# A change to a kernel

A Trainium2 kernel in Tile. Each change is traced through the code before it is run; then its result is given, and at the end why.

## The inputs

From the reference program:

~~~python
D_MODEL = 1024
BATCH = 1
SEQ = 256
DEPTH = 1
N_MEM = 256
EPS = 1e-6
S5_WIDTH = D_MODEL // 2
S5_GROUP = 16
S5_GROUPS = S5_WIDTH // S5_GROUP
S5_STATE = 64
DT_MIN = 1e-3
DT_MAX = 1e-1
M_WIDTH = D_MODEL // 2
M_HEADS = 4
M_HEAD_DIM = M_WIDTH // M_HEADS
M_CONV = 4
M_CHUNK = 128
X_HEADS = 4
X_HEAD_DIM = D_MODEL // X_HEADS
D_FF = ((8 * D_MODEL // 3 + 255) // 256) * 256
FFN_CONV = 3
IN_WIDTHS = (S5_WIDTH, M_WIDTH, M_WIDTH, M_WIDTH, M_WIDTH, M_HEADS, M_HEADS, 2 * D_MODEL)
IN_WIDTH = sum(IN_WIDTHS)
DEPTH_2 = 2
Q_BLOCK = 128
LN_EPS = 1e-5
RMS_EPS = 1e-5
N_BUCKETS = 32
MAX_DISTANCE = 2048
N_BIAS_COLS = 16
A_HEADS = 4
A_QK = 64
A_V = 128
B_PAIRS = ((128, 1), (512, 4), (2048, 16))
B_HEADS = 4
B_DIM = 64
C_HEADS = 8
C_KV_GROUPS = 2
C_DIM = 64
CMP_LEN = 32
CMP_STRIDE = 16
CMP_HIDDEN = 256
SLC_BLOCK = 64
SLC_TOP_N = 16
SLC_Q_CHUNK = 32
WIN_SIZE = 512
D_HEADS = 8
D_Q_LORA = 384
D_KV_LORA = 256
D_NOPE = 64
D_ROPE = 32
D_V = 64
ROPE_THETA = 10000.0
CONV_W = 3
def setup_inputs(seed=0):
    out = dict(first_inputs(seed))
    for name, value in second_inputs(seed + 1).items():
        if name != "x":
            out[name + "_2"] = value
    return out
def setup_inputs(seed=0):
    import zlib
    import numpy as np
    out = dict(_drawn_inputs(seed))
    spreads = {}
    factors = {'s5_lam_re': 64.0,
     's5_lam_im': 41.72,
     's5_b_re': 60.504,
     's5_b_im': 59.528,
     's5_c_re': 58.384,
     's5_c_im': 59.496,
     's5_log_dt': 43.184,
     's5_b_glu': 8.0,
     'm_conv_b': 8.0,
     'm_b_i': 8.0,
     'm_norm_g': 4.997,
     'b_gate': 8.0,
     'x_norm_g': 8.0,
     'mem_norm_g': 8.0,
     'f_norm_g': 3.629,
     'f_conv_b': 7.372,
     'ev_lambda_2': 3.395,
     'ev_subln_2': 8.0,
     'od_cmp_pe_2': 8.0,
     'od_q_norm_2': 8.0,
     'od_kv_norm_2': 8.0,
     'ffn_conv_b_2': 8.0}
    for name, (base, spread) in spreads.items():
        noise = np.random.default_rng([zlib.crc32(name.encode()), seed]).standard_normal(out[name].shape)
        drawn = base * np.exp(spread * noise) if base else spread * noise
        out[name] = jnp.asarray(drawn.astype(out[name].dtype))
    for name, factor in factors.items():
        out[name] = (out[name] * factor).astype(out[name].dtype)
    return out
~~~

## The kernel

This version passes the check below. Parts that the changes do not touch are left out, as marked.

~~~python
import itertools
import math
from contextlib import ExitStack
import numpy as np
import concourse.bacc as bacc
import concourse.bass as bass
import concourse.tile as tile
from concourse import mybir
from concourse.bass_utils import run_bass_kernel_spmd
F32 = mybir.dt.float32
F32R = mybir.dt.float32r
AF = mybir.ActivationFunctionType
# ... lines 13 to 16 left out
P = 128
S = 256
# ... lines 19 to 21 left out
ECOR = math.e / E32 - 1.0
# ... lines 23 to 78 left out
def chunked(w, C, cols=None, rows=None):
# ... lines 80 to 84 left out
    K, N = w.shape
    kt = K // P
    return np.ascontiguousarray(
        w.reshape(kt, P, N // C, C).transpose(2, 1, 0, 3).reshape(N // C, P, kt * C))
# ... lines 89 to 91 left out
def fcols(m):
    m = np.asarray(m)
    t, n = m.shape
    return np.ascontiguousarray(m.reshape(t, n // P, P).transpose(2, 1, 0).reshape(P, -1))
class Pack:
    def __init__(self):
        self.parts, self.off, self.n = [], {}, 0
    def add(self, name, arr):
        arr = np.asarray(arr)
        full = np.zeros((P, arr.shape[1]), np.float32)
        full[: arr.shape[0]] = arr
        self.off[name] = (self.n, arr.shape[1])
        self.n += arr.shape[1]
# ... lines 105 to 107 left out
def host_arrays(i):
# ... lines 109 to 115 left out
    A["w_fm"] = chunked(np.concatenate([w_in[:, :1536], w_in[:, 2568:]], axis=1), P)
# ... lines 117 to 154 left out
    pk.add("b_gate", fcol(g["b_gate"]))
# ... lines 156 to 172 left out
    pe_.add("ll", np.concatenate([gp(g["s5_lam_re"][0]), gp(g["s5_lam_im"][0])], axis=1))
    pe_.add("ldt", gp(np.repeat(g["s5_log_dt"][0][:, None], 64, axis=1)))
    A["early"] = pe_.array()
    ps = Pack()
# ... lines 177 to 188 left out
    cs, sn = np.cos(ang).T, np.sin(ang).T
    c32 = np.concatenate([cs, cs])
    s32 = np.concatenate([-sn, sn])
# ... lines 192 to 194 left out
    po.add("ts", np.concatenate([np.zeros_like(s32)] * 2 + [s32] * 2))
# ... lines 196 to 228 left out
def _program(ctx, tc, nc, a, offs, dump):
    V, ACT, G, PE = nc.vector, nc.scalar, nc.gpsimd, nc.tensor
    off_c, off_s, off_o, off_e = offs
    pool = lambda st, name, bufs, **k: st.enter_context(tc.tile_pool(name=name, bufs=bufs, **k))
    cp = pool(ctx, "cp", 1)
    xp = pool(ctx, "xp", 2)
    hp = pool(ctx, "hp", 1)
    wr = pool(ctx, "wr", 4)
    wh, wl = pool(ctx, "wh", 3), pool(ctx, "wl", 3)
    wp = {"hi": itertools.cycle([wh]), "lo": itertools.cycle([wl])}
    tp = pool(ctx, "tp", 2)
    sm = pool(ctx, "sm", 4)
    dr = pool(ctx, "dr", 1, space=DRAM)
    pg = pool(ctx, "pg", 3, space=PSUM)
    pa = pool(ctx, "pa", 4, space=PSUM)
    pm = pool(ctx, "pm", 1, space=PSUM)
    cnt = [0]
    def T(pl, shape, tag, dt=F32, **k):
        cnt[0] += 1
        return pl.tile(list(shape), dt, tag=tag, name="%s_%d" % (tag, cnt[0]), **k)
    mult, add, sub = ALU.mult, ALU.add, ALU.subtract
    stt = V.scalar_tensor_tensor
    tt = V.tensor_tensor
    ts = V.tensor_scalar
    act = ACT.activation
    mm = PE.matmul
    x = T(xp, [P, 8, S], "x")
    consts = T(cp, [P, a["consts"].shape[1]], "consts")
    C = {k: consts[:, o:o + n] for k, (o, n) in off_c.items()}
    ident = C["ident"]
    ones = T(cp, [P, P], "ones")
    G.memset(ones, 1.0)
    mhalf = T(cp, [P, 8], "mhalf")
    G.memset(mhalf, -0.5)
    zcol = T(cp, [P, 1], "zcol")
    G.memset(zcol, 0.0)
    ebase = T(cp, [P, 16], "ebase")
# ... lines 266 to 279 stand in the diff
        src = src[:, c0:src.shape[-1] if c1 is None else c1]
        n = src.shape[-1]
        with tc.high_priority(WPRI):
            raw = T(wr, [P, n], "raw")
            nc.sync.dma_start(raw, src)
            hi, lo = [T(next(wp[s]), [P, n], s, F32R) for s in ("hi", "lo")]
            ACT.copy(hi, raw)
            tt(lo, raw, hi, op=sub)
        return hi, lo
    def fm_mm(ps, w, kt, cw, c0, xh, xl, start=True, stop=True, skip=False):
        hi, lo = w
        for k in range(kt):
            o = k * cw + c0
            mm(ps, hi[:, o:o + P], xh[:, k, :], start=start and k == 0, stop=False, skip_group_check=skip)
            mm(ps, hi[:, o:o + P], xl[:, k, :], start=False, stop=False, skip_group_check=skip)
            mm(ps, lo[:, o:o + P], xh[:, k, :], start=False, stop=stop and k == kt - 1, skip_group_check=skip)
    def tm_mm(ps, w, ks, cw, tok, xh, xl, start=True, stop=True, skip=False):
        hi, lo = w
        t = slice(tok * P, tok * P + P)
        for j, k in enumerate(ks):
            wsl = slice(j * cw, (j + 1) * cw)
            mm(ps, xh[:, k, t], hi[:, wsl], start=start and j == 0, stop=False, skip_group_check=skip)
            mm(ps, xh[:, k, t], lo[:, wsl], start=False, stop=False, skip_group_check=skip)
            mm(ps, xl[:, k, t], hi[:, wsl], start=False, stop=stop and j == len(ks) - 1, skip_group_check=skip)
    class Two:
        def __init__(self, *tiles):
            self.tiles = tiles
        def __getitem__(self, ix):
            return self.tiles[ix[1]][ix[0], ix[2]]
    def gemm_pairs(name, pairs, kt, xh, xl, evac, cw=P, single=None, raw=None, join=False, ahead=None, ring=None,
                   joint=None):
        for j, pr in enumerate(pairs):
            early_ = 0 if raw is None else min(2, raw["tiles"])
            apart = early_ == 1 or (single is not None and j == len(pairs) - 1)
            if early_ == 2:
                rps = raw["banks"](2)
                for n in range(2):
                    fm_mm(rps[n], wload(name, 2 * pr + n), kt, P, 0, raw["h"], raw["l"])
                evac(j, raw["fix"](rps))
                continue
            pl_, tag_ = next(ring) if ring and not apart else (pg, "g")
            ps = T(pl_, [P, 2, S], tag_) if not apart else None
            for n in range(2):
                nt = 2 * pr + n
                per = cw // P
                if n < early_:
                    rps = raw["banks"](1)
                    fm_mm(rps[0], wload(name, nt), kt, P, 0, raw["h"], raw["l"])
                    continue
                if nt % per == 0:
                    segs = [(k, min(8, kt - k)) for k in range(0, kt, 8)]
                    if ahead:
                        segs, ws = ahead.pop(0)
                    else:
                        ws = [wload(name, nt // per, k * cw, (k + m) * cw) for k, m in segs]
                if early_:
                    pn = T(pa, [P, S], "a")
                else:
                    pn = T(pg, [P, S], "g") if apart else ps[:, n, :]
                for (k, m), w in zip(segs, ws):
                    fm_mm(pn, w, m, cw, (nt % per) * P, xh[:, k:], xl[:, k:],
                          start=k == 0 and (apart or not join or n == 0), stop=k + m == kt, skip=join)
                if apart and not early_:
                    single(nt, pn)
            if early_:
                evac(j, Two(raw["fix"](rps)[:, 0, :], pn))
            elif not apart:
                evac(j, ps)
    def fm_joint(ps, w, ks, X, first, last):
        hi, lo = w
# ... lines 350 to 356 left out
    def gemm_joint(name, kt, X, joint, single, ring):
        xh, xl = X[:, :, 0, :], X[:, :, 1, :]
        for nt in range(8):
# ... lines 360 to 365 left out
            for ks in segs:
                w = wload(name, nt, ks[0] * P, (ks[-1] + 1) * P)
                if nt == 7:
                    fm_mm(pn, w, len(ks), P, 0, xh[:, ks[0]:], xl[:, ks[0]:], start=ks[0] == 0, stop=ks[-1] + 1 == kt)
# ... lines 370 to 383 left out
    def gemm_tm(name, ch, xh, xl, evac, cw=256):
        for j, c in enumerate(ch):
# ... lines 386 to 391 left out
            for k0 in range(0, 8, step):
                k1 = min(8, k0 + step)
                w = wload(name, c, cw * k0, cw * k1)
                for t in range(2):
                    tm_mm(pt[t], w, range(k0, k1), cw, t, xh, xl,
                          start=k0 == 0 and (t == 0 or cw > 256), stop=k1 == 8, skip=cw == 256)
            evac(j, ps if cw == 256 else pt)
    def col_sums(st, groups):
# ... lines 400 to 402 left out
        while any(todo):
            for c, lst in enumerate(todo):
# ... lines 405 to 408 left out
                for b in range(2):
                    mm(st[:, 2 * c + b:2 * c + b + 1], p[:, b * P:(b + 1) * P], ones[:, 0:1],
                       start=seen == 1 and b == 0, stop=seen == total and b == 1, skip_group_check=True)
    def pair_sums(pieces, st, col):
        for b in range(2):
            lst = [(p, n) for p, w in pieces for n in range(w)]
            for k, (p, n) in enumerate(lst):
                mm(st[:, col + b:col + b + 1], p[:, n, b * P:(b + 1) * P], ones[:, 0:1],
# ... lines 417 to 421 left out
    def folded(pairs, singles):
# ... lines 423 to 425 left out
        G.tensor_tensor(acc, pairs[0], pairs[1], op=add)
# ... lines 427 to 445 left out
    def row_bcast(cols, at=None):
# ... lines 447 to 450 left out
    def rstd_cols(st, n, d, eps, tag):
        ms = T(sm, [P, n], tag + "ms")
        act(ms, st, AF.Copy, scale=1.0 / d, bias=eps)
        r = T(sm, [P, n], tag + "r")
        G.tensor_tensor(r, ms, mhalf[:, :n], op=ALU.pow)
        return r
    def rms_cols(x, kt, eps, at=None):
        st = T(*(at or (pm,)), [P, 2], "g" if at else "m")
        col_sums(st, [folded(*squares(x, kt))])
        return rstd_cols(st, 2, kt * P, eps, "rms")
    def split(src, h, l, scale=None):
# ... lines 462 to 464 left out
        else:
            act(h, src, AF.Copy, scale=scale)
            stt(l, src, scale, h, op0=mult, op1=sub)
    def half(v, tag):
        h = T(cp, list(v.shape), tag)
        ts(h, v, 0.5, None, op0=mult)
        return h
    def raw_scaled(x, g, b, n):
        uh, ul = T(hp, [P, 8, n], "xh", F32R), T(hp, [P, 8, n], "xl", F32R)
        with tc.high_priority(LPRI):
            for c, v in zip(range(S, n), (g, b)):
                split(v, uh[:, :, c], ul[:, :, c])
            for k in range(8):
                act(uh[:, k, 0:S], x[:, k, :], AF.Copy, scale=g[:, k:k + 1])
                stt(ul[:, k, 0:S], x[:, k, :], g[:, k:k + 1], uh[:, k, 0:S], op0=mult, op1=sub)
        return dict(h=uh, l=ul, n=n)
    def rms_split(x, kt, g, eps, h, l, pl):
        with tc.high_priority(LPRI):
            r = rms_cols(x, kt, eps)
        raw = raw_scaled(x, g, None, S)
        with tc.high_priority(LPRI):
# ... lines 486 to 488 left out
            for k in range(kt):
                t = T(tp, [P, S], "sq", bufs=3)
                stt(t, x[:, k, :], g[:, k:k + 1], rs, op0=mult, op1=mult)
# ... lines 492 to 494 left out
            raw["tiles"] -= n
# ... lines 496 to 503 left out
        raw.update(fix=fix, banks=banks, tiles=NRMS)
        return raw
    def rms_defer(x, kt, g, eps, h, l, at=None):
        for k in range(kt):
            act(h[:, k, :], x[:, k, :], AF.Copy, scale=g[:, k:k + 1])
            stt(l[:, k, :], x[:, k, :], g[:, k:k + 1], h[:, k, :], op0=mult, op1=sub)
# ... lines 510 to 524 left out
    def act_split():
        return T(hp, [P, 8, S], "xh", F32R), T(hp, [P, 8, S], "xl", F32R)
    def ffn(norm, up, dn, cw, cb, both, evac):
        with tc.tile_pool(name="ff%d" % cnt[0], bufs=1) as fp:
# ... lines 529 to 532 left out
            def conv(ps, col):
                y = T(fp, [P, S], "cv", bufs=4)
                act(y, ps, AF.Identity, bias=cb[:, col:col + 1], scale=cw[:, 3 * col + 2:3 * col + 3])
                stt(y[:, 1:], ps[:, :S - 1], cw[:, 3 * col + 1:3 * col + 2], y[:, 1:], op0=mult, op1=add)
                stt(y[:, 2:], ps[:, :S - 2], cw[:, 3 * col:3 * col + 1], y[:, 2:], op0=mult, op1=add)
                return y
            def ev(n, ps):
                if both:
                    ya = conv(ps[:, 0, :], n)
                    yb = conv(ps[:, 1, :], NFF + n)
                    ge = T(fp, [P, S], "ge", bufs=2)
                    act(ge, ya, AF.Gelu_apprx_tanh)
                    tt(ge, ge, yb, op=mult)
                else:
                    yb = conv(ps[:, 1, :], n)
                    ge = T(fp, [P, S], "ge", bufs=2)
                    act(ge, yb, AF.Gelu_apprx_tanh)
                    tt(ge, ge, ps[:, 0, :], op=mult)
                split(ge, mh[:, n, :], ml[:, n, :])
            ring = itertools.cycle([(pa, "a")] * RA + [(pg, "g")] * RG) if RA else None
            gemm_pairs(up, range(NFF), 8, h, l, ev, raw=raw, ring=ring)
            gemm_joint(dn, NFF, mx, evac["joint"], evac["single"], ring)
    def residual(x, xn):
        def ev(j, ps):
            tt(xn[:, 2 * j:2 * j + 2, :], ps, x[:, 2 * j:2 * j + 2, :], op=add)
        def single(n, ps):
            with tc.high_priority(LPRI):
                tt(xn[:, n, :], ps, x[:, n, :], op=add)
        def joint(n, ps):
            tt(xn[:, n, :], ps[:, 0, :], x[:, n, :], op=add)
# ... lines 563 to 577 stand in the diff
        n, r = t16("n"), t16("r")
        rnd(n, th, 2.0 / math.pi)
        stt(r, n, -1.5703125, th, op0=mult, op1=add)
        stt(r, n, -4.837512969970703125e-4, r, op0=mult, op1=add)
        stt(r, n, -7.549789948768648e-8, r, op0=mult, op1=add)
        z, w = t16("z"), t16("w")
        cs, q2 = t2("cs"), t2("q2")
        cn, sn, cq, sq = cs[:, 0], cs[:, 1], q2[:, 0], q2[:, 1]
        tt(z, r, r, op=mult)
# ... lines 587 to 593 stand in the diff
        stt(cn, cn, 4.166664568298827e-2, z, op0=add, op1=mult)
        tt(cn, cn, z, op=mult)
        stt(cn, z, -0.5, cn, op0=mult, op1=add)
        ts(cn, cn, 1.0, None, op0=add)
# ... lines 598 to 604 stand in the diff
        pz = T(bp, [P, 2, 16, 5], "pz")
        G.memset(pz[:, 0, :, 0:1], 1.0)
        G.memset(pz[:, 1, :, 0:1], 0.0)
        def cmul(o, x_, y_, conj=False):
            sh = list(o.shape)
            n_ = len(sh) > 3 and sh[3] or 1
            u, v = [T(bp, sh, "cm%d_%d" % (n_, q_), bufs=2 if n_ == 1 else 1) for q_ in range(2)]
            tt(u, x_, y_, op=mult)
            tt(v, x_, y_[:, ::-1], op=mult)
            if conj:
                tt(o[:, 0], u[:, 0], u[:, 1], op=add)
                tt(o[:, 1], v[:, 1], v[:, 0], op=sub)
            else:
                tt(o[:, 0], u[:, 0], u[:, 1], op=sub)
                tt(o[:, 1], v[:, 0], v[:, 1], op=add)
        cmul(cs, cs, q2)
# ... lines 621 to 633 stand in the diff
        cmul(cz[:, :, :, 2], cz[:, :, :, 3], p1)
        cmul(cz[:, :, :, 0:2], cz[:, :, :, 2:4], sq2)
        cmul(pz[:, :, :, 3:5], pz[:, :, :, 1:3], sq2)
# ... lines 637 to 646 stand in the diff
        CR = T(bp, [P, 16, 5, 2, 16], "CR")
        CN = T(bp, [P, 16, 5, 2, 16], "CN")
        KS = T(bp, [P, 16, P], "KS")
        bt = [T(bp, [P, 2, 4, 4, 2, 16], "w4%d" % q) for q in range(2)]
        ST = T(bp, [P, 2, 16, 65], "ST")
        V.memset(ST[:, :, :, 0:1], 0.0)
        V.memset(CR, 0.0)
        G.memset(KS, 0.0)
        G.memset(CN, 0.0)
        for q in range(2):
            V.memset(bt[q], 0.0)
        return CR, CN, KS, bt, ST
    def s5_steps(bp, K5, U, prep, zero):
# ... lines 660 to 666 stand in the diff
        halves = [(g, slice(64 * g, 64 * g + 64)) for g in range(2)]
        def outer(xa, ya, xb, yb, nt, op):
            sh = [P, 8, nt, 16]
            m = [T(bp, sh, "so", bufs=2), T(bp, sh, "hs")]
            for t, x_, y_ in ((m[0], xa, ya), (m[1], xb, yb)):
                tt(t, bc(x_[:, :, :, None], sh), bc(y_[:, :, None, :], sh), op=mult)
            tt(m[0], m[0], m[1], op=op)
            return m[0]
        def inputs(b):
            s8 = slice(8 * b, 8 * b + 8)
            cr, ci, br, bi = cz[:, 0, s8], cz[:, 1, s8], b_re[:, s8, :], b_im[:, s8, :]
            pr, pi, xr, xi = pz[:, 0, s8], pz[:, 1, s8], c_re[:, s8, :], c_im[:, s8, :]
            m = outer(pr, xr, pi, xi, 5, sub)
            for g, hs in halves:
                ACT.copy(CR[hs, s8, :, g, :], m[hs])
            m = outer(pr, xi, pi, xr, 5, add)
            for g, hs in halves:
                ACT.copy(CN[hs, s8, :, g, :], m[hs])
            for r_, ops in enumerate(((cr, br, ci, bi, 4, sub), (cr, bi, ci, br, 4, add))):
                m = outer(*ops)
                for q in range(2):
                    for g, hs in halves:
                        act(bt[q][hs, r_, :, :, g, :], m[hs, 4 * q:4 * q + 4], AF.Copy, scale=1.0 - 2 * r_)
            for q4 in range(2):
                s4 = slice(8 * b + 4 * q4, 8 * b + 4 * q4 + 4)
                BR, BI = bt[q4][:, 0], bt[q4][:, 1]
                for src, dst in ((BR, VR), (BI, VI)):
                    tr = T(pa, [P, 4, P], "a")
                    for q in range(4):
                        PE.transpose(tr[:, q, :], src[:, q].rearrange("p t g h -> p (t g h)"), ident)
                    ACT.copy(dst[:, s4, :], tr)
# ... lines 698 to 708 left out
        def state():
# ... lines 710 to 715 left out
            for b in range(4):
                vp = T(pa, [P, 2, 4, 64], "a")
                for r_, W in enumerate((VR, VI)):
# ... lines 719 to 721 left out
        def combine(k, d0, n_):
            d = 1 << k
            dst = ST[:, :, :, d0:d0 + 2 * d * (n_ - 1) + 1:2 * d]
# ... lines 725 to 728 left out
            tt(t1, src, bc(ak[:, k, 0][:, None, :, None], sh), op=mult)
            tt(t2, src[:, ::-1], bc(ax[:, k][:, :, :, None], sh), op=mult)
            tt(dst, dst, t1, op=add)
            tt(dst, dst, t2, op=add)
# ... lines 733 to 739 left out
        def output():
            U2 = box["U2"]
            y = T(bp, [P, 4, S], "w40")
            Y4 = T(bp, [P, 4, 4, 64], "w41")
            for b in range(2):
                yp = T(pa, [P, 2, 4, 64], "a")
                for k in range(2 * b, 2 * b + 2):
                    for t in range(4):
                        for step in range(3):
                            for j in range(4):
                                jj = 4 * k + j
                                w = (KS[:, jj, 32 * t:32 * t + 32] if step == 0
                                     else (CR, CN)[step - 1][:, jj, t + 1].rearrange("p g h -> p (g h)"))
                                v = U2[:, jj, :] if step == 0 else ST[:, step - 1, jj, 0:64]
                                mm(yp[32 * j:32 * j + 32, k % 2, t, :], w, v, start=step == 0, stop=step == 2,
                                   skip_group_check=True)
                    Y = Y4[:, k]
                    stt(Y, U[:, k], C["s5_d"][:, k:k + 1], yp[:, k % 2], op0=mult, op1=add)
                    act(y[:, k, :].rearrange("p (c t) -> p t c", t=4), Y, AF.Gelu_apprx_tanh)
            dump("s5y", y)
            return y
        return inputs, state, scan, output
    def s5_glu(bp, b2, y):
        yx = T(bp, [P, 2, 4, S], "KS", F32R)
        ysh, ysl = yx[:, 0], yx[:, 1]
        bgl = half(C["b_glu"], "bglu")
        def ev(j_, ps):
            s2 = slice(2 * j_, 2 * j_ + 2)
            sg = T(b2, [P, 2, S], "msg", bufs=1)
            for q in range(2):
                act(sg[:, q], ps[:, q, :], AF.Tanh, bias=bgl[:, 2 * j_ + q:2 * j_ + q + 1], scale=0.5)
            stt(sg, sg, 1.0, y[:, s2, :], op0=add, op1=mult)
# ... lines 772 to 778 stand in the diff
        na = t8("na")
        stt(na, fg, -1.0, fg, op0=mult, op1=ALU.min)
        z = pexp(fl(na), [P, 8], "mz")
        s_, q_, p_ = T(bp, [P, 8], "ls"), T(bp, [P, 8], "lq"), T(bp, [P, 8], "lp")
        ts(s_, z, 2.0, None, op0=add)
        V.reciprocal(s_, s_)
        tt(s_, s_, z, op=mult)
        tt(q_, s_, s_, op=mult)
        ts(p_, q_, 1.0 / 13, 1.0 / 11, op0=mult, op1=add)
        for d in (9, 7, 5, 3, 1):
            tt(p_, p_, q_, op=mult)
            ts(p_, p_, 1.0 / d, None, op0=add)
        stt(p_, p_, 2.0, s_, op0=mult, op1=mult)
        lf = t8("lf")
        stt(lf, fg, 0.0, p_.rearrange("p (c h) -> p c h", c=2), op0=ALU.min, op1=sub)
        st = T(pm, [P, 16], "m")
        mm(st[:, 0:8], K5["tri"], fl(lf), start=True, stop=True)
        mm(st[:, 8:12], ones, lf[:, 0, :], start=True, stop=True)
        mm(st[0:4, 12:13], lf[:, 0, :], ones[:, 0:1], start=True, stop=True)
        bcum = t8("bcum")
        V.tensor_copy(fl(bcum), st[:, 0:8])
        w = t8("w_")
        tt(w, ig, bcum, op=sub)
        w0g = T(bp, [P, 4], "w0g")
        tt(w0g, st[:, 8:12], w[:, 0, :], op=add)
        g0 = T(bp, [4, 1], "g0")
        V.tensor_copy(g0, st[0:4, 12:13])
        wrow = T(pa, [4, 2, P], "a")
        for c in range(2):
            PE.transpose(wrow[:, c, :], w[:, c, :], ident)
        M = T(bp, [4, 2, P], "M")
        zr = T(bp, [4, P], "zr")
        V.memset(zr, 0.0)
        V.tensor_tensor_scan(M[:, 0, :], zr, wrow[:, 0, :], 0.0, op0=add, op1=ALU.max)
        mprev = T(bp, [4, 1], "mprev")
        tt(mprev, g0, M[:, 0, P - 1:P], op=add)
        V.tensor_tensor_scan(M[:, 1, :], zr, wrow[:, 1, :], mprev, op0=add, op1=ALU.max)
        mt = T(pm, [P, 2, 4], "m")
        for c in range(2):
            PE.transpose(mt[:, c, :], M[:, c, :], ident[0:4, 0:4])
# ... lines 819 to 824 stand in the diff
            mb = T(pa, [P, 2, P], "a")
            mm(mb.rearrange("p c t -> p (c t)"), bc(ident[0:4, h:h + 1], [4, P]),
               M.rearrange("p c t -> p (c t)"), start=True, stop=True)
            arg = T(b2, [P, 3, P], "arg", bufs=1)
            tt(arg[:, 0:3:2, :], mb, bc(K5["mpos"][:, None, :], [P, 2, P]), op=add)
            dm = T(b2, [P, 3, P], "dm")
            act(dm[:, 0, :], arg[:, 0, :], AF.Exp, bias=w[:, 0, h:h + 1], scale=-1.0)
            act(dm[:, 1, :], mb[:, 1, :], AF.Exp, bias=w0g[:, h:h + 1], scale=-1.0)
            act(dm[:, 2, :], arg[:, 2, :], AF.Exp, bias=w[:, 1, h:h + 1], scale=-1.0)
            sp = T(pa, [P, 3, P], "a")
            mm(sp[:, 0:2, :].rearrange("p c t -> p (c t)"), qk[:, 4 + h, 0:P], qk[:, h, :], start=True, stop=True)
            mm(sp[:, 2, :], qk[:, 4 + h, P:S], qk[:, h, P:S], start=True, stop=True)
            pT = T(b2, [P, 3, P], "pT")
            stt(pT, sp, 0.25 * P ** -0.5, dm, op0=mult, op1=mult)
            num = T(pa, [P, 2, 132], "a")
            mm(num[:, 0, :129], pT[:, 0, :], vm[:, 0, h, :129], start=True, stop=True)
            mm(num[:, 1, :129], pT[:, 1, :], vm[:, 0, h, :129], start=True, stop=False)
            mm(num[:, 1, :129], pT[:, 2, :], vm[:, 1, h, :129], start=False, stop=True)
            rd = T(sm, [P, 2], "mrd")
            act(rd, num[:, :, 128], AF.Abs)
            tt(rd, rd, em[:, :, h], op=ALU.max)
            V.reciprocal(rd, rd)
            for c in range(2):
                stt(hs[:, c, h, :], num[:, c, 0:P], rd[:, c:c + 1], og[:, c, h * P:(h + 1) * P], op0=mult, op1=mult)
                jk = T(b2, [P, P], "jk")
                act(jk, hs[:, c, h, :], AF.Square, accum_out=ssq[:, 4 * c + h:4 * c + h + 1])
        r = rstd_cols(ssq, 8, P, 1e-6, "mls")
        yx = T(xp, [P, 2, 4, S], "x", F32R)
        ymh, yml = yx[:, 0], yx[:, 1]
        for h in range(4):
            tr = T(pa, [P, S], "a")
            for c in range(2):
                hn = T(b2, [P, P], "hn")
                ts(hn, hs[:, c, h, :], r[:, 4 * c + h:4 * c + h + 1], None, op0=mult)
                PE.transpose(tr[:, c * P:(c + 1) * P], hn, ident)
            g = C["m_norm_g"][:, h:h + 1]
            act(ymh[:, h, :], tr, AF.Copy, scale=g)
            stt(yml[:, h, :], tr, g, ymh[:, h, :], op0=mult, op1=sub)
        return ymh, yml
# ... lines 864 to 868 left out
    def cross(ap_, x1):
# ... lines 870 to 872 left out
        ms_, mc_ = rms_defer(mem, 8, C["mem_norm_g"], 1e-6, memh, meml)
# ... lines 874 to 886 left out
        gemm_pairs("x_wk", range(4), 8, memh, meml, ev_k)
        gemm_tm("x_wv", range(4), memh, meml, ev_v)
        xh, xl = act_split()
        rs, _ = rms_defer(x1, 8, C["x_norm_g"], 1e-6, xh, xl)
        qh, ql = [T(ap_, [P, 8, S], "q" + s, F32R) for s in "hl"]
        oh, ol = T(ap_, [P, 8, S], "oh", F32R), T(ap_, [P, 8, S], "ol", F32R)
        def x_scores(h, ps):
# ... lines 894 to 904 left out
            ts(nm, nm, 1.0 / 16, None, op0=mult)
            p = T(ap_, [P, 2, S], "xp", bufs=2)
            den = T(sm, [P, 2], "xden")
            for t in range(2):
                act(p[:, t, :], sp[:, t, :], AF.Exp, bias=nm[:, t:t + 1], scale=1.0 / 16, accum_out=den[:, t:t + 1])
            V.reciprocal(den, den)
            for t in range(2):
                ts(p[:, t, :], p[:, t, :], den[:, t:t + 1], None, op0=mult)
# ... lines 913 to 925 left out
        held = []
# ... lines 927 to 930 left out
        gemm_pairs("x_wq", range(4), 8, xh, xl, ev)
        x_out(*held.pop(0))
        x2 = T(xp, [P, 8, S], "x")
        gemm_pairs("x_wo", range(4), 8, oh, ol, **residual(x1, x2))
        return x2
    def ln_stats(z):
        with tc.high_priority(LPRI):
            st = T(pm, [P, 4], "m")
            col_sums(st, [folded(*tiles(z, 8)), folded(*squares(z, 8))])
        return st
    def ln_rstd(st):
        nmu, mq = T(sm, [P, 2], "lnmu"), T(sm, [P, 2], "lnmq")
        act(nmu, st[:, 0:2], AF.Copy, scale=-1.0 / D)
        act(mq, st[:, 2:4], AF.Copy, scale=1.0 / D, bias=1e-5)
        var = T(sm, [P, 2], "lnv")
        G.tensor_tensor(var, nmu, nmu, op=mult)
        G.tensor_tensor(var, mq, var, op=sub)
        r = T(sm, [P, 2], "lnr")
        G.tensor_tensor(r, var, mhalf[:, :2], op=ALU.pow)
        return nmu, r
    def layer_norm(z, g, b, h, l, xn, pl, tr_="lnrow", tf="fx"):
        st = ln_stats(z)
        raw = raw_scaled(z, g, b, S + 2)
        with tc.high_priority(LPRI):
            nmu, r = ln_rstd(st)
            nr = T(sm, [P, 2], "lnn")
            G.tensor_tensor(nr, nmu, r, op=mult)
# ... lines 958 to 961 left out
            for k, w in ((0, 1), (1, 1), (2, 2), (4, 2), (6, 2)):
# ... lines 963 to 965 left out
                for n in range(w):
                    c = k + n
                    act(f[:, n, :], rn, AF.Identity, scale=g[:, c:c + 1], bias=b[:, c:c + 1])
                    stt(u[:, n, :], z[:, c, :], g[:, c:c + 1], rr, op0=mult, op1=mult)
# ... lines 970 to 973 left out
            raw["tiles"] -= n
# ... lines 975 to 985 left out
        raw.update(fix=fix, banks=banks, tiles=NRAW if tf == "fx" else NROD)
        return raw
    def last_norm(z):
        gb = T(hp, [P, 2, D], "xh")
        nc.scalar.dma_start(gb, bass.AP(a["ln_last"].tensor, 0, [[0, P], [D, 2], [1, D]]))
        u = T(hp, [P, 2, D], "xl")
        o = T(xp, [P, 2, D], "x")
        st = ln_stats(z)
# ... lines 994 to 999 left out
        with tc.high_priority(LPRI):
            nmu, r = ln_rstd(st)
        for k in range(6, 8):
            turn(k)
        for t in range(2):
            for q in range(2):
                c = slice(512 * q, 512 * q + 512)
                stt(u[:, t, c], zt[t][q], nmu[:, t:t + 1], gb[:, 0, c], op0=add, op1=mult)
        for t, c0, n in ((0, 0, 512), (0, 512, 512), (1, 0, 512), (1, 512, 256), (1, 768, 256)):
            c = slice(c0, c0 + n)
            stt(o[:, t, c], u[:, t, c], r[:, t:t + 1], gb[:, 1, c], op0=mult, op1=add)
            nc.sync.dma_start(a["out"][t * P:(t + 1) * P, c], o[:, t, c])
    def residual_a(x, zt):
        def ev(j, ps):
            s2 = slice(2 * j, 2 * j + 2)
            stt(zt[:, s2, :], x[:, s2, :], ALPHA, ps, op0=mult, op1=add)
        def single(n, ps):
            with tc.high_priority(LPRI):
                stt(zt[:, n, :], x[:, n, :], ALPHA, ps, op0=mult, op1=add)
        def joint(n, ps):
            stt(zt[:, n, :], x[:, n, :], ALPHA, ps[:, 0, :], op0=mult, op1=add)
            tt(zt[:, n, :], ps[:, 1, :], zt[:, n, :], op=add)
        return dict(evac=ev, single=single, joint=joint)
    def biased(out, ps, bias, scale, low, init=3e38):
# ... lines 1024 to 1033 left out
        held = {}
# ... lines 1035 to 1041 left out
    def even(ap_, xh, xl, W, rs, rc, keep):
# ... lines 1043 to 1047 left out
        lp = C["lam"].rearrange("p (a d) -> p a d", a=4)
# ... lines 1049 to 1051 left out
        V.tensor_reduce(ls, lm, axis=AX.X, op=add)
        le = pexp(ls, [P, 2], "lexp")
        nlam = T(ap_, [P, 1], "nlam")
        stt(nlam, le[:, 1:2], -LAM_INIT, le[:, 0:1], op0=add, op1=sub)
# ... lines 1056 to 1064 left out
        def a_scores(h2):
            wts = T(ap_, [P, 2, 3 * P], "ew", bufs=2)
            for t in range(2):
# ... lines 1068 to 1076 left out
                den = T(sm, [P, 2, 2], "eden")
                for hh in range(2):
                    for m in range(2):
                        lo_ = nm[:, hh, m:m + 1]
                        biased(sb[:, hh, m, :], sps[hh][:, m, :n], W[:, 2 * h2 + hh, S - n:], 0.125, lo_)
                        act(sb[:, hh, m, :], sb[:, hh, m, :], AF.Exp, bias=lo_, scale=-1.0,
                            accum_out=den[:, hh, m:m + 1])
                V.reciprocal(den, den)
                ts(den[:, :, 1:2], den[:, :, 1:2], nlam, None, op0=mult)
                for hh in range(2):
                    ts(sb[:, hh, 1, :], sb[:, hh, 1, :], den[:, hh, 1:2], None, op0=mult)
                    stt(wts[:, hh, t * P:t * P + n], sb[:, hh, 0, :], den[:, hh, 0:1], sb[:, hh, 1, :],
# ... lines 1089 to 1101 left out
        def a_norm():
            oa = oa_[0]
            st = T(pm, [P, 8], "m")
            for h in range(4):
                sq = T(tp, [P, 1, S], "sq", bufs=3)
                act(sq[:, 0, :], oa[:, h, :], AF.Square)
                pair_sums([(sq, 1)], st, 2 * h)
            r = rstd_cols(st, 8, P, 1e-5, "ea")
            ts(r, r, 1.0 - LAM_INIT, None, op0=mult)
            for hp_ in range(2):
                rb = row_bcast([r[:, 4 * hp_ + j:4 * hp_ + j + 1] for j in range(4)])
                for j in range(2):
                    h = 2 * hp_ + j
                    t = T(tp, [P, S], "sq", bufs=3)
                    stt(t, oa[:, h, :], C["subln"], rb[:, j * S:(j + 1) * S], op0=mult, op1=mult)
# ... lines 1117 to 1120 left out
        def evb(i, dst, order):
            def f(j, ps):
                tt(order(dst[:, 2 * i:2 * i + 2, :]), halves2(ps), halves2(bc2(rs)), op=mult)
# ... lines 1124 to 1129 left out
        def b_qk(i):
            gemm_pairs("ev_fm", [4 + 2 * i], 8, xh, xl, evb(i, qb, back2))
            gemm_pairs("ev_fm", [5 + 2 * i], 8, xh, xl, evb(i, kb, halves2))
        def b_scores(h2):
            pb = []
            for t in range(2):
# ... lines 1136 to 1138 left out
                den = T(sm, [P, 2], "bden")
# ... lines 1140 to 1155 left out
                for hh in range(2):
                    act(sb[:, hh], sb[:, hh], AF.Exp, bias=nm[:, hh:hh + 1], scale=-1.0, accum_out=den[:, hh:hh + 1])
                V.reciprocal(den, den)
                for hh in range(2):
                    ts(sb[:, hh], sb[:, hh], den[:, hh:hh + 1], None, op0=mult)
# ... lines 1161 to 1173 left out
        steps = dict(aq=lambda: gemm_pairs("ev_fm", range(4), 8, xh, xl, evq),
                     av=lambda: gemm_tm("ev_tm", range(2), xh, xl, evva), keep=keep, an=a_norm)
        for i in range(3):
            steps["bq%d" % i] = lambda i=i: b_qk(i)
            steps["bv%d" % i] = lambda i=i: gemm_tm("ev_tm", [2 + i], xh, xl, evvb(i))
# ... lines 1179 to 1183 left out
    def odd(ap_, xh, xl, W, KO, raw):
        X2 = T(ap_, [P, 2, 2, S], "s4")
        X = [X2[:, j] for j in range(2)]
# ... lines 1187 to 1211 left out
        def kv0():
            gemm_pairs("od_fm", [0], 8, xh, xl, evc, raw=raw)
            for u in range(2):
              xe = T(ap_, [P, 16, 2, 16], "ow1", bufs=2)
              xes.append(xe)
              G.memset(xe, 0.0)
              for half in range(2):
                  src = X[u][:, :, 16 * half:16 * half + 240].rearrange("p g (c l) -> p l g c", l=16)[:, 0:16:2]
                  tt(xe[:, 8 * half:8 * half + 8, :, 0:15], src,
                     bc(pe[:, u, 8 * half:8 * half + 8][:, :, None, None], [P, 8, 2, 15]), op=add)
# ... lines 1222 to 1224 left out
        def evv(j, pt):
# ... lines 1226 to 1229 left out
            ts(gn, gn, 1.0, None, op0=add)
# ... lines 1231 to 1242 left out
        def qproj():
# ... lines 1244 to 1246 left out
            gemm_pairs("od_fm", [3, 4], 8, xh, xl, evqr, raw=raw)
        def ksproj():
            gemm_pairs("od_fm", [1], 8, xh, xl, lambda j, ps: evc(1, ps), raw=raw)
        kcb = T(ap_, [P, 2, 16], "okc")
        G.memset(kcb, 0.0)
# ... lines 1252 to 1264 left out
        def cmp_mlp(u):
# ... lines 1266 to 1282 left out
            ts(hz, hz, 0.044715, 1.0, op0=mult, op1=add)
            tt(hz, hz, hx_, op=mult)
            act(hz, hz, AF.Exp, scale=-2.0 * math.sqrt(2.0 / math.pi))
            ts(hz, hz, 1.0, None, op0=add)
# ... lines 1287 to 1302 left out
        def tmproj():
            gemm_tm("od_tm", [0], xh, xl, evv, cw=280)
        def compressed():
# ... lines 1306 to 1308 left out
            G.memset(wc, NEG)
            for t in range(2):
                n, c0 = (7, 159) if t == 0 else (15, 31)
                G.tensor_copy(wc[:, t, :, :, 0:n],
# ... lines 1313 to 1323 left out
            ts(cmx, cmx, -1e29, None, op0=ALU.max)
# ... lines 1325 to 1329 left out
            ts(cdf, cdf, 1e-30, None, op0=ALU.max)
# ... lines 1331 to 1339 left out
        def c_scores(i):
            QS = late["QS"]
            nm = T(sm, [P, 2, 2, 2], "cnm")
            den = T(sm, [P, 2, 2, 2], "cden")
            pbs = []
            for t in range(2):
# ... lines 1346 to 1352 left out
                for g in range(2):
                    for b in range(2):
                        lo_ = nm[:, t, g, b:b + 1]
                        biased(sb[:, g, b, :], sps[g][:, b, :n], W[:, g * 4 + i, S - n:], 0.125, lo_)
                        act(sb[:, g, b, :], sb[:, g, b, :], AF.Exp, bias=lo_, scale=-1.0,
                            accum_out=den[:, t, g, b:b + 1])
                pbs.append(sb)
            V.reciprocal(den, den)
            for t in range(2):
                tt(den[:, t], den[:, t], gt[:, t, 8:24].rearrange("p (b g i) -> p g b i", b=2, g=2)[:, :, :, i],
                   op=mult)
                for g in range(2):
                    for b in range(2):
                        ts(pbs[t][:, g, b, :], pbs[t][:, g, b, :], den[:, t, g, b:b + 1], None, op0=mult)
# ... lines 1367 to 1387 left out
        def ckvproj():
            late["ckv"] = T(ap_, [P, 2, S], "ockv")
            gemm_pairs("od_fm", [2], 8, xh, xl, evk)
        def ckvnorm():
            ckx, ckv = T(hp, [P, 2, 2, S], "xl", F32R), late["ckv"]
            late["ckx"] = ckx
            late["k"] = rms_defer(ckv, 2, C["kv_norm"], 1e-5, ckx[:, 0], ckx[:, 1], (pg,))
        def cqproj():
            cqb = T(ap_, [P, 2, 3, S], "ocx", F32R)
            late["cqx"] = cqx = [cqb[:, n] for n in range(2)]
            for n in range(3):
                ps = T(pg, [P, S], "g")
                fm_mm(ps, wload("od_fm", 10 + n), 8, P, 0, xh, xl)
                ACT.copy(cq[:, n, :], ps)
            qrs, _ = rms_defer(cq, 3, C["q_norm"], 1e-5, cqx[0], cqx[1], (pg,))
            te = late["te"] = T(ap_, [P, 2, S], "oks")
            tt(te, KO["teo"].rearrange("p (a s) -> p a s", a=2), bc2(qrs), op=mult)
        def krproj():
            ps = T(pg, [P, S], "g")
            fm_mm(ps, wload("od_fm", 13), 8, P, 0, xh, xl)
            t = T(tp, [P, S], "sq", bufs=3)
            kr = late["kr"] = T(ap_, [P, S], "okr")
            tt(kr[0:64], ps[64:128], KO["ts"][64:128], op=mult)
# ... lines 1411 to 1424 left out
        def ukproj():
            ckx = late["ckx"]
            gemm_pairs("od_uk", range(2), 2, ckx[:, 0], ckx[:, 1], evuk, cw=512)
# ... lines 1428 to 1437 left out
        def uqproj():
            late["QD"] = T(hp, [P, 8, S], "xl")
            gemm_pairs("od_uq", range(4), 3, *late["cqx"], evuq, cw=256)
        blk = ((0, slice(0, P)), (1, slice(P, 3 * P)))
        def d_scores(h2):
# ... lines 1443 to 1445 left out
            den = T(sm, [P, 2, 2], "dden")
            for hh in range(2):
# ... lines 1448 to 1451 left out
                for t, sl in blk:
                    biased(sb[:, hh, sl], sp[:, sl], KO["causal"][:, sl], 96.0 ** -0.5, nm[:, hh, t:t + 1])
                    act(sb[:, hh, sl], sb[:, hh, sl], AF.Exp, bias=nm[:, hh, t:t + 1], scale=-1.0,
                        accum_out=den[:, hh, t:t + 1])
            V.reciprocal(den, den)
            for hh in range(2):
                for t, sl in blk:
                    ts(sb[:, hh, sl], sb[:, hh, sl], den[:, hh, t:t + 1], None, op0=mult)
# ... lines 1460 to 1474 left out
        attention(steps, "C", 4, c_scores, c_out)
# ... lines 1476 to 1479 left out
    with ExitStack() as ph:
        bp = pool(ph, "bp", 1)
        b2 = pool(ph, "b2", 2)
        early = T(bp, [P, a["early"].shape[1]], "early")
        with tc.high_priority(1000):
            nc.scalar.dma_start(early, a["early"])
            first = []
            for half_ in range(2):
                with tc.high_priority(4000 - WPRI):
                    first.append(wload("w_fm", 0, 512 * half_, 512 * half_ + 512))
# ... lines 1490 to 1493 left out
            C.update({k: early[:, o:o + n] for k, (o, n) in off_e.items()})
        zero = s5_zero(bp)
        nc.sync.dma_start(consts, a["consts"])
        cs5 = T(bp, [P, a["cs5"].shape[1]], "cs5")
        nc.sync.dma_start(cs5, a["cs5"])
        K5 = {k: cs5[:, o:o + n] for k, (o, n) in off_s.items()}
        xh, xl = act_split()
        rs, rc = rms_defer(x, 8, C["mix_norm_g"], 1e-6, xh, xl)
# ... lines 1502 to 1506 left out
        gemm_pairs("w_fm", range(2), 8, xh, xl, ev_u, ahead=ahead)
        prep = s5_prep(bp)
        s5_inputs, s5_state, s5_scan, s5_output = s5_steps(bp, K5, U, prep, zero)
        qk = T(xp, [P, 8, S], "x")
        def ev_qk(j, ps):
            hv = T(b2, [P, 2, S], "msg", bufs=1)
            tt(hv, ps, bc2(rs), op=mult)
            cv = T(b2, [P, 2, S], "mcv")
            for n in range(2):
                col = 2 * j + n
                cw = C["mcw"][:, 4 * col:4 * col + 4]
                y = cv[:, n, :]
                act(y, hv[:, n, :], AF.Identity, bias=C["mcb"][:, col:col + 1], scale=cw[:, 3:4])
                for d in range(1, 4):
                    stt(y[:, d:], hv[:, n, :S - d], cw[:, 3 - d:4 - d], y[:, d:], op0=mult, op1=add)
            sg = T(b2, [P, 2, S], "msg", bufs=1)
            act(sg, cv, AF.Tanh, scale=0.5)
            stt(qk[:, 2 * j:2 * j + 2, :], sg, 1.0, cv, op0=add, op1=mult)
        for j in range(4):
            gemm_pairs("w_fm", [2 + j], 8, xh, xl, lambda _, ps, j=j: ev_qk(j, ps))
            if j >= 2:
                s5_inputs(j - 2)
        vm = T(bp, [P, 2, 4, 132], "vm")
        G.memset(vm[:, :, :, 128:132], 1.0)
        og = T(bp, [P, 2, 512], "og")
        ifs = T(bp, [P, 2, 8], "ifs")
        def ev_vif(j, pt):
            for t in range(2):
                act(vm[:, t, 0:2, 0:128], pt[t][:, 0:256].rearrange("p (h d) -> p h d", h=2), AF.Copy,
                    scale=rc[:, t:t + 1])
                stt(ifs[:, t, :], pt[t][:, 256:264], rc[:, t:t + 1], C["m_bif"], op0=mult, op1=add)
        def ev_vm(j, ps):
            for t in range(2):
# ... lines 1540 to 1546 stand in the diff
                act(o, ps[:, t, :], AF.Tanh, scale=rch[:, t:t + 1])
                ts(o, o, 0.5, 0.5, op0=mult, op1=add)
        gemm_tm("w_vif", range(1), xh, xl, ev_vif, cw=264)
        s5_state()
# ... lines 1551 to 1567 stand in the diff
            stt(gm[:, s2, :], gm[:, s2, :], 1.0, ps, op0=add, op1=mult)
        gemm_pairs("w_brm", range(4), 4, ymh, yml, ev_bm, cw=256)
        ysh, ysl = s5_glu(bp, b2, y5)
        mgh, mgl = act_split()
        def ev_bs(j, ps):
            s2 = slice(2 * j, 2 * j + 2)
            stt(gs[:, s2, :], gs[:, s2, :], 1.0, ps, op0=add, op1=mult)
            tt(gs[:, s2, :], gs[:, s2, :], gm[:, s2, :], op=add)
            split(gs[:, s2, :], mgh[:, s2, :], mgl[:, s2, :], 0.5)
        gemm_pairs("w_brs", range(4), 4, ysh, ysl, ev_bs, cw=256)
        x1 = T(xp, [P, 8, S], "x")
        gemm_pairs("w_out", range(4), 8, mgh, mgl, **residual(x, x1))
        dump("x1", x1)
    wh2, wl2 = pool(ctx, "wh2", WXB), pool(ctx, "wl2", WXB)
    wp = {"hi": itertools.cycle([wh] * 3 + [wh2] * WXB), "lo": itertools.cycle([wl] * 3 + [wl2] * WXB)}
    with ExitStack() as ph:
        x2 = cross(pool(ph, "cx", 1), x1)
    dump("x2", x2)
    x3 = T(xp, [P, 8, S], "x")
    ffn(lambda h, l, pl: rms_split(x2, 8, C["f_norm_g"], 1e-6, h, l, pl),
        "f_up", "f_dn", C["fcw"], C["fcb"], True, residual(x2, x3))
    dump("x3", x3)
    xa = T(xp, [P, 8, S], "x")
    h, l = act_split()
    rs, rc = rms_defer(x3, 8, C["final_norm_g"], 1e-6, h, l)
    def keep():
        for k in range(8):
            stt(xa[:, k, :], x3[:, k, :], C["final_norm_g"][:, k:k + 1], rs, op0=mult, op1=mult)
# ... lines 1596 to 1598 left out
    with ExitStack() as ph:
# ... lines 1600 to 1605 left out
        ts(vsb, vp, 8.0, None, op0=mult)
# ... lines 1607 to 1611 left out
        z = T(xp, [P, 8, S], "x")
        gemm_pairs("ev_out", range(4), 6, yh, yl, join=True, **residual_a(xa, z))
    for i in range(2):
        def norm(j, zt, xn):
            g, b = C["ln_g%d%d" % (i, j)], C["ln_b%d%d" % (i, j)]
            return lambda h, l, pl, *tags: layer_norm(zt, g, b, h, l, xn, pl, *tags)
        if i == 1:
            with ExitStack() as ph:
                ap_ = pool(ph, "od", 1)
                cod = T(ap_, [P, a["cod"].shape[1]], "cod")
# ... lines 1622 to 1628 left out
                z = T(xp, [P, 8, S], "x")
                gemm_pairs("od_out", range(4), 8, yh, yl, join=True, **residual_a(xa, z))
        dump("z%d0" % i, z)
        xa, z0 = T(xp, [P, 8, S], "x"), z
        z = T(xp, [P, 8, S], "x")
        ffn(norm(0, z0, xa), "g_up%d" % i, "g_dn%d" % i, C["gcw%d" % i], C["gcb%d" % i], False,
            residual_a(xa, z))
        dump("z%d1" % i, z)
        if i == 0:
            xa = T(xp, [P, 8, S], "x")
            norm_od = norm(1, z, xa)
    last_norm(z)
def kernel(**inputs):
    arrays, offs = host_arrays(inputs)
    nc = bacc.Bacc("TRN2", target_bir_lowering=False, num_devices=1)
    a = {k: nc.dram_tensor(k, v.shape, F32, kind="ExternalInput").ap() for k, v in arrays.items()}
# ... lines 1645 to 1650 left out
~~~

## The check

Each version is built for the chip and then run in the instruction-level simulator with its race detector on. The run must end, and the outputs must be finite and agree with the reference within bounds. A version can fail by a data race, a semaphore race, a deadlock, NaN or inf, wrong values, a read of memory that it has not written, or a refusal by the build. The simulator fills memory that was never written with NaN and refuses most reads of bytes that still belong to an earlier tile. Tile gives a tile its slot at its first write; tiles of one tag take their slots in the order in which the code first writes them, while other ready work may be reordered; a deadlock over slots is found when the kernel is built. The race detector takes semaphore waits and drains, with what follows from them, as order. Queue order serves between TensorE's matmuls and transposes, except in the row-tile case below; on another engine it does not order a compute instruction's write after an earlier compute instruction's read, whatever the distance. It also counts as data races, when nothing orders them, two engines on one PSUM bank and 32-partition quadrant, reads included; two matmuls from different row tiles of one tiling mode into one bank and quadrant; and two Pool instructions in which different Q7 cores both read or both write the same 16 partitions, the cores being counted from each operand's start partition. A wait on an engine's compute instruction covers its earlier compute instructions. Most reads of SBUF or PSUM bytes last written under another tensor's name are refused, padding included.

## Change 1, to the kernel above

~~~diff
--- before.py
+++ after.py
@@ -266,14 +266,14 @@
     G.memset(ebase, E32)
     def bc(ap, shape):
         return ap.to_broadcast(list(shape))
-    def pexp(x, shape, tag):
+    def pexp(x, shape, tag, eng=V):
         n = shape[-1]
         assert len(shape) == 2
         r = T(sm, shape, tag)
         G.tensor_tensor(r, ebase[:shape[0], :n], x, op=ALU.pow)
         c = T(sm, shape, tag + "c")
-        ts(c, x, ECOR, 1.0, op0=mult, op1=add)
-        tt(r, r, c, op=mult)
+        eng.tensor_scalar(c, x, ECOR, 1.0, op0=mult, op1=add)
+        eng.tensor_tensor(r, r, c, op=mult)
         return r
     def wload(name, i, c0=0, c1=None):
         src = a[name][i]
@@ -563,15 +563,20 @@
             tt(xn[:, n, :], ps[:, 1, :], xn[:, n, :], op=add)
         return dict(evac=ev, single=single, joint=joint)
     def s5_prep(bp):
+        tt, ts = G.tensor_tensor, G.tensor_scalar
         t16 = lambda tag, n=16: T(bp, [P, n], tag)
+        s_ = t16("st")
+        def stt(o, x_, c, y_, op0, op1):
+            ts(s_, x_, c, None, op0=op0)
+            tt(o, s_, y_, op=op1)
         t2 = lambda tag: T(bp, [P, 2, 16], tag)
         ll, ldt = C["ll"].rearrange("p (a j) -> p a j", a=2), C["ldt"]
         lr, li = ll[:, 0], ll[:, 1]
-        dt = pexp(ldt, [P, 16], "s5dt")
+        dt = pexp(ldt, [P, 16], "s5dt", G)
         xt = t2("xt")
         tt(xt, ll, bc(dt[:, None, :], [P, 2, 16]), op=mult)
         xr, th = xt[:, 0], xt[:, 1]
-        er = pexp(xr, [P, 16], "s5er")
+        er = pexp(xr, [P, 16], "s5er", G)
         def rnd(out, x, scale):
             ts(out, x, scale, MAGIC, op0=mult, op1=add)
             ts(out, out, MAGIC, None, op0=sub)
@@ -587,7 +592,7 @@
         ts(sn, z, -1.9515295891e-4, 8.3321608736e-3, op0=mult, op1=add)
         tt(sn, sn, z, op=mult)
         stt(sn, sn, -1.6666654611e-1, z, op0=add, op1=mult)
-        stt(sn, sn, 1.0, r, op0=mult, op1=mult)
+        tt(sn, sn, r, op=mult)
         tt(sn, sn, r, op=add)
         ts(cn, z, 2.443315711809948e-5, -1.388731625493765e-3, op0=mult, op1=add)
         tt(cn, cn, z, op=mult)
@@ -598,7 +603,8 @@
         j = t16("j")
         rnd(j, n, 0.25)
         stt(j, j, -4.0, n, op0=mult, op1=add)
-        stt(w, j, -1.0, j, op0=mult, op1=ALU.max)
+        ts(w, j, -1.0, 0.0, op0=mult, op1=ALU.max)
+        stt(w, j, 0.0, w, op0=ALU.max, op1=add)
         ts(cq, w, -1.0, 1.0, op0=mult, op1=add)
         ts(sq, w, -1.0, 2.0, op0=mult, op1=add)
         tt(sq, sq, j, op=mult)
@@ -621,13 +627,13 @@
         p1 = pz[:, :, :, 1]
         tt(p1, cs, bc(er[:, None, :], [P, 2, 16]), op=mult)
         a1, den, l2 = t2("a1"), t16("den"), t2("l2")
-        tt(l2, ll, ll, op=mult)
-        tt(den, l2[:, 0], l2[:, 1], op=add)
+        V.tensor_tensor(l2, ll, ll, op=mult)
+        V.tensor_tensor(den, l2[:, 0], l2[:, 1], op=add)
         V.reciprocal(den, den)
         cmul(pz[:, :, :, 2], p1, p1)
         sq2 = bc(pz[:, :, :, 2:3], [P, 2, 16, 2])
         ts(a1[:, 0], p1[:, 0], -1.0, None, op0=add)
-        V.tensor_copy(a1[:, 1], p1[:, 1])
+        G.tensor_copy(a1[:, 1], p1[:, 1])
         cz = T(bp, [P, 2, 16, 4], "cz")
         cmul(cz[:, :, :, 3], a1, ll, conj=True)
         tt(cz[:, :, :, 3], cz[:, :, :, 3], bc(den[:, None, :], [P, 2, 16]), op=mult)
@@ -637,10 +643,10 @@
         NL = 5
         ak = T(bp, [P, NL, 2, 16], "ak")
         ax = T(bp, [P, NL, 2, 16], "ax")
-        V.tensor_copy(ak[:, 0], pz[:, :, :, 4])
+        G.tensor_copy(ak[:, 0], pz[:, :, :, 4])
         for k in range(1, NL):
             cmul(ak[:, k], ak[:, k - 1], ak[:, k - 1])
-        V.tensor_copy(ax[:, :, 0], ak[:, :, 1])
+        G.tensor_copy(ax[:, :, 0], ak[:, :, 1])
         ts(ax[:, :, 1], ak[:, :, 1], -1.0, None, op0=mult)
         return pz, cz, ak, ax
     def s5_zero(bp):
@@ -660,7 +666,7 @@
         pz, cz, ak, ax = prep
         CR, CN, KS, bt, ST = zero
         NL = 5
-        VR = T(bp, [P, 16, P], "gs")
+        VR = T(xp, [P, 16, P], "x")
         VI = T(bp, [P, 16, P], "gm")
         g16 = lambda nm: K5[nm].rearrange("p (j h) -> p j h", h=16)
         b_re, b_im, c_re, c_im = g16("b_re"), g16("b_im"), g16("c_re"), g16("c_im")
@@ -772,7 +778,7 @@
             split(sg, ysh[:, s2, :], ysl[:, s2, :], 0.5)
         gemm32("w_glu", range(2), 4, y, ev)
         return ysh, ysl
-    def mlstm(bp, b2, K5, ifs, qk, vm, og):
+    def mlstm_gates(bp, K5, ifs):
         ig, fg = ifs[:, :, 0:4], ifs[:, :, 4:8]
         t8 = lambda tag: T(bp, [P, 2, 4], tag)
         fl = lambda X: X.rearrange("p c h -> p (c h)")
@@ -819,6 +825,9 @@
         ea = t8("ea")
         stt(ea, bcum, -1.0, mt, op0=mult, op1=sub)
         em = pexp(fl(ea), [P, 8], "mem_").rearrange("p (c h) -> p c h", c=2)
+        return w, w0g, M, em
+    def mlstm(bp, b2, K5, gates, qk, vm, og):
+        w, w0g, M, em = gates
         hs = T(bp, [P, 2, 4, P], "hs")
         ssq = T(bp, [P, 8], "ssq")
         for h in range(4):
@@ -1540,7 +1549,6 @@
                 act(vm[:, t, 2:4, 0:128], ps[:, t, :].rearrange("p (h d) -> p h d", h=2), AF.Copy,
                     scale=rc[:, t:t + 1])
         rch = half(rc, "rch")
-        bgt = half(C["b_gate"], "bgt")
         def ev_o(j, ps):
             for t in range(2):
                 o = og[:, t, j * 256:(j + 1) * 256]
@@ -1551,17 +1559,21 @@
         gemm_tm("w_tm", range(1, 2), xh, xl, ev_vm)
         gemm_tm("w_tm", range(2, 4), xh, xl, ev_o)
         s5_scan()
-        ymh, yml = mlstm(bp, b2, K5, ifs, qk, vm, og)
-        gs = T(bp, [P, 8, S], "gs")
-        gm = T(bp, [P, 8, S], "gm")
+        mg = mlstm_gates(bp, K5, ifs)
+        ymh, yml = mlstm(bp, b2, K5, mg, qk, vm, og)
+        bgt = half(C["b_gate"], "bgt")
+        gate = [T(bp, [P, 8, S], tag) for tag in ("gs", "gm")]
         def ev_g(j, ps):
-            dst = gs if j < 4 else gm
+            dst = gate[j // 4]
             gp = T(b2, [P, 2, S], "mcv")
             tt(gp, ps, bc2(rs), op=mult)
             for n in range(2):
                 act(dst[:, (2 * j + n) % 8, :], gp[:, n, :], AF.Tanh, bias=bgt[:, 2 * j + n:2 * j + n + 1],
                     scale=0.5)
-        gemm_pairs("w_fm", range(6, 14), 8, xh, xl, ev_g)
+        def gates(js):
+            gemm_pairs("w_fm", [6 + j for j in js], 8, xh, xl, lambda i, ps: ev_g(js[i], ps))
+        gates(range(8))
+        gs, gm = gate
         y5 = s5_output()
         def ev_bm(j, ps):
             s2 = slice(2 * j, 2 * j + 2)
~~~

### Trace

1. The diff, hunk by hunk.
- `pexp` gains `eng=V`; its last two instructions go to `eng`. Buffers: `sm` tiles of the given tag and of tag+"c".
- `s5_prep`: `tt`, `ts` become GpSimd; a scratch `s_` (tag "st", `[P,16]`, pool `bp`) and a local two-instruction `stt` are added; both `pexp` calls pass `G`.
- `sn`: a multiply by 1.0 and r becomes `tt(sn, sn, r, op=mult)`.
- `w`: the one-instruction max of -j and j becomes a `ts` and an `stt`.
- `l2` and `den` stay on VectorE; `a1[:, 1]`, `ak[:, 0]`, `ax[:, :, 0]` copies move to GpSimd.
- `VR` moves from `bp` tag "gs" to `xp` tag "x" (`bufs` 2).
- `mlstm` is split into `mlstm_gates` and `mlstm`; `w, w0g, M, em` are handed over.
- `bgt` is created later; `gs`, `gm` become `gate[0]`, `gate[1]`; the gate GEMM runs through `gates(range(8))`.

2. `pexp` on GpSimd. `eng.tensor_scalar(c, x, ECOR, 1.0, ...)` and `eng.tensor_tensor(r, r, c, op=mult)` read `sm`, `ldt` and `xr`, all SBUF. GpSimd may not touch PSUM, and nothing here is in PSUM. The other callers keep `V`. `xt` waits on `dt` through Tile's dependency tracking. Values are unchanged.

3. The local `stt`. Could a shared scratch break an in-place call such as `stt(r, n, -1.5703125, th, ...)` followed by `stt(r, n, ..., r, ...)`? `ts(s_, x_, c, None, op0=op0)` writes `s_`, then `tt(o, s_, y_, op=op1)` reads it with y, so o may alias x or y. The next call rewrites `s_` after that read; Tile tracks the write-after-read on the tile. All operands are `[P,16]`, full partitions from 0, so each Q7 core stays in its own 16 partitions. `stt(cn, z, -0.5, cn, op0=mult, op1=add)` gives -0.5z+cn, as before.

4. `w`. For j=-2: `ts` gives max(2, 0)=2; `stt` gives max(-2,0)+2=2. For j=1: max(-1,0)=0, then 1+0=1. For j=0: 0. So w=|j|, the old max(-j, j). The `sn` change drops a multiply by 1.0 only.

5. `l2`, `den`, `cmul`, copies. `tt(cz[:, :, :, 3], ..., bc(den...))` on GpSimd reads `den` after `V.reciprocal`; an ordinary tracked cross-engine dependency. `cmul` closes over the local `tt`, so it runs wholly on GpSimd, SBUF to SBUF. The memsets of `pz` were on G already and write disjoint columns from `p1`.

6. `VR` in `xp`, tag "x". Size: 16·128·4 = 8 KiB per partition, and an "x" tile is 8·256·4 = 8 KiB, so the slot does not grow. Question: which slot does it get? `xp = pool(ctx, "xp", 2)` gives two slots and no call overrides this.
- First "x" tile: `x`, the input, the operand of `rms_defer(x, 8, ...)`. Its last reader is `residual(x, x1)`, where `tt(xn[...], ps, x[...], op=add)` runs in the `w_out` GEMM, at the end of the phase.
- Second: `qk`. Its tile() call stands after `s5_steps(...)`, but a slot comes at the first write. `ev_qk(0, ps)` writes `qk[:, 0:2, :]` at j=0. `VR` is first written in `s5_inputs(j - 2)`, at j=2. So in the tag's write order `qk` precedes `VR`.
- Third: `VR`. Slots 0 and 1 hold `x` and `qk`.

7. When can slot 0 or 1 be released? `x` is released after `x1` is computed, which needs `mgh` from `gs`, which needs `ev_bs` over `ysh`, from `s5_glu(bp, b2, y5)`, from `s5_output`, which uses the state computed from `VR`. So slot 0 cannot come first. `qk` is read by `mm(sp[:, 0:2, :]..., qk[:, 4 + h, 0:P], qk[:, h, :], ...)` in `mlstm`, for h=0..3; slot 1 is free only after h=3. By data alone `mlstm` does not need `VR`, so this would be a long wait rather than a cycle, if nothing else ties the two.

8. Does something else tie them? PSUM pool `pa` has four slots of tag "a". In `s5_inputs(b)`, each `q4` has `for src, dst in ((BR, VR), (BI, VI))`: a `tr = T(pa, [P, 4, P], "a")`, four transposes, then `ACT.copy(dst[:, s4, :], tr)`. Two calls give eight `tr` tiles, in their write order t1..t8; odd ones go to `VR`, even ones to `VI`.
- t1: its copy into `VR` waits for an "x" slot; t1 stays live.
- t2: copied into `VI`, whose slot is `bp` "gm", with the later gate `gm` behind it; t2 can be released.
- t3: stays live. t4: can be released.
- t5 stays live. t6: can be released. t7: stays live.
t1, t3, t5 and t7 then hold all four slots, even granting every `VI` copy. t8 has no slot, and no "a" tile after t8 in the write order has one either.

9. What does `mlstm` need? `mlstm_gates` takes `wrow = T(pa, [4, 2, P], "a")`; `mlstm` takes `mb`, `sp`, `num` per head, all of the same tag and all after t8. The matmul into `sp`, which reads `qk`, needs an "a" slot. So: `VR` waits for `qk` to be released; `qk` is released after `sp` for h=3; `sp` waits for an "a" slot; the "a" slots wait for the copies into `VR`. That is a cycle, with no reordering out of it, because tiles of one tag take slots in code order.

10. The same cycle by a second path: in `s5_state`, `vp = T(pa, [P, 2, 4, 64], "a")` with `for r_, W in enumerate((VR, VI))` also precedes `wrow` in the code. Its matmul lines are left out; the verdict does not need them. Before the change `VR` sat in "gs", whose only other tenant came after `mlstm`, so no slot wait was involved.

11. Could `VR` sit in the slot `mlstm` later uses for `yx`? `yx = T(xp, [P, 2, 4, S], "x", F32R)` is fourth in the order, behind `VR`, so it cannot go ahead of it and does not help.

12. `mlstm` split. `mlstm_gates` uses `ig, fg`, `t8`, `fl`, `K5`; the remaining printed part of `mlstm` uses `w, w0g, M, em`, all returned. `K5["mpos"]` still arrives as a parameter. No name is lost in printed lines.

13. Gates. `js[i]` on `range(8)` gives j=0..7, pairs 6..13 as before; `gate[j // 4]` picks `gs` for 0..3 and `gm` for 4..7. `bgt` is written by `half` before `ev_g` reads it. `mg` is passed by position, and the function name `gates` does not collide with the parameter.

14. Weighing. The arithmetic moved to GpSimd is legal and equal in value, and the renaming is clean. The move of `VR` makes a third live "x" tile in two slots, and the four "a" slots tie its wait back to `mlstm`. The cycle is present on every schedule that respects tag order, and it should be found when the kernel is built, before any value is computed. The forecast is a deadlock over slots.

Verdict before the run: it deadlocks (chance of passing: 3 in 100).

### Result

The version deadlocked.

~~~text
DeadlockException: Deadlock detected!
Tile x_86_439 (needed by I-704, InstTensorCopy from kernel.py::703) is waiting for a slot of tag 'x' of pool 'xp' (bufs=2); all of that tag's slots are held by x_1_90, x_88_441.
Tile a_155_887 (needed by I-888, InstMatmult from kernel.py::702) is waiting for a slot of tag 'a' of pool 'pa' (bufs=4); all of that tag's slots are held by a_127_699, a_130_724, a_151_856, a_154_881.
Tile gm_294_1498 (needed by I-1822, InstActivation from kernel.py::1571) is waiting for a slot of tag 'gm' of pool 'bp' (bufs=1); all of that tag's slots are held by gm_87_440.
Tile mcv_350_1950 (needed by I-1951, InstTensorTensor from kernel.py::1569) is waiting for a slot of tag 'mcv' of pool 'b2' (bufs=2); all of that tag's slots are held by mcv_334_1820, mcv_342_1885.
Tile hi_377_2322 (needed by I-2324, InstTensorCopy from kernel.py::286) is waiting for a slot of tag 'hi' of pool 'wh' (bufs=3); all of that tag's slots are held by hi_365_2226, hi_369_2258, hi_373_2290.
Tile raw_394_2426 (needed by I-2427, InstDMACopy from kernel.py::284) is waiting for a slot of tag 'raw' of pool 'wr' (bufs=4); all of that tag's slots are held by raw_376_2320, raw_382_2355, raw_385_2372, raw_390_2391.
If the tiles on a line above must be live at the same time, raise bufs= for their tag or give some of them another tag.
  line 1658, in kernel: with tile.TileContext(nc, schedule_with_timeline_sim=True) as tc:
~~~

## Why change 1 failed

Another version passed the same check. Against the failing version:

~~~diff
--- before.py
+++ after.py
@@ -666,7 +666,7 @@
         pz, cz, ak, ax = prep
         CR, CN, KS, bt, ST = zero
         NL = 5
-        VR = T(xp, [P, 16, P], "x")
+        VR = T(bp, [P, 16, P], "gs")
         VI = T(bp, [P, 16, P], "gm")
         g16 = lambda nm: K5[nm].rearrange("p (j h) -> p j h", h=16)
         b_re, b_im, c_re, c_im = g16("b_re"), g16("b_im"), g16("c_re"), g16("c_im")
~~~

`VR = T(xp, [P, 16, P], "x")` adds a third live tile to a tag with two slots, `xp = pool(ctx, "xp", 2)`. Tile gives a slot at the first write. `x` and then `qk` (first written in `ev_qk` at j=0) take both before the first `ACT.copy(dst[:, s4, :], tr)` into `VR` at j=2. The message says so: `x_86_439`, needed by I-704, waits while `x_1_90` and `x_88_441` (likely `x` and `qk`) hold the tag.

`x` lives until `residual(x, x1)`. `qk` lives until `mlstm` has read it for the last head, into `sp = T(pa, [P, 3, P], "a")`. But the transposes for `VR` wait in tag "a". Four tiles hold its slots: `a_127_699`, `a_130_724`, `a_151_856`, `a_154_881`. `a_155_887` has none, and `wrow`, `mb` and `sp` come later in that tag. So `VR` waits for `qk`, `qk` for `sp`, and `sp` for copies into `VR`. The `gm`, `mcv`, `hi` and `raw` lines likely follow from this.

The deciding rule is slot order, at first write and in code order; the message confirms the held slots. The repair returns `VR` to `bp` tag "gs", whose only other printed tenant, `gate[0]`, is written after `mlstm`. That removes the cycle itself.

On a chip. The build stops while the instructions are being ordered, so no program exists and nothing reaches a chip.

The trace in hindsight. The forecast was right, and so was its cause. Steps 6 to 9 decided it. The message bears out the count in step 8. It names four holders of "a", and `a_155_887` lies 6 above `a_154_881`, as one transposed tile with four transposes and a copy would. It is likely the last `VI` tile, the step's t8. The holders' first numbers, which count calls of `T`, step by three (127 to 130, 151 to 154), while the printed loop makes two tiles per `q4`; so the left-out lines of `inputs` likely make one more. It does not alter the cycle. Step 10 said that its matmul lines are left out, and step 12 claimed only the printed lines. The repaired version passed, so the Pool arithmetic and the `mlstm` split of steps 2 to 5, 12 and 13 hold in the simulator.

To carry over. When a tile moves to another pool tag, list that tag's slots and the live tiles first written before it. Then follow whether the last reader of any of them needs a slot in a second tag that the moved tile's own producers are holding.
